# A change to a kernel

A Trainium2 kernel in raw Bass. Each change is traced through the code before it is run; then its result is given, and at the end why.

## The inputs

From the reference program:

~~~python
D_MODEL = 1024
BATCH = 1
SEQ = 256
DEPTH = 2
N_MIXERS = 2
SSM_GROUP = 16
SSM_GROUPS = D_MODEL // SSM_GROUP
SSM_STATE = 64
DT_MIN = 1e-3
DT_MAX = 1e-1
SSM_C_STD = 0.5
SB_HEADS = 16
SB_HEAD_DIM = D_MODEL // SB_HEADS
Q_BLOCK = 128
FFN_HIDDEN = -(-8 * D_MODEL // (3 * 256)) * 256
DEEPNORM_ALPHA = (2 * DEPTH) ** 0.25
DEEPNORM_BETA = (8 * DEPTH) ** -0.25
LN_EPS = 1e-5
N_SSM_LAYERS = (DEPTH + 1) // 2
N_SB_LAYERS = DEPTH // 2
ATT_HEADS = 8
ATT_KV_HEADS = 2
ATT_HEAD_DIM = 64
ATT_GROUP = ATT_HEADS // ATT_KV_HEADS
WINDOW = 128
ATT_BLOCK = 128
ROPE_DIM = ATT_HEAD_DIM // 4
ROPE_THETA = 500000.0
M_HEADS = 4
M_QK_DIM = 64
M_V_DIM = 128
M_CHUNK = 64
D_FF = 4 * D_MODEL
EPS = 1e-6
ATT_Q_W = ATT_HEADS * ATT_HEAD_DIM
ATT_KV_W = ATT_KV_HEADS * ATT_HEAD_DIM
M_QK_W = M_HEADS * M_QK_DIM
M_V_W = M_HEADS * M_V_DIM
IN_WIDTHS = (ATT_Q_W, ATT_KV_W, ATT_KV_W, M_QK_W, M_QK_W, M_V_W, M_V_W, 2 * M_HEADS, 2 * D_MODEL)
D_IN = sum(IN_WIDTHS)
def setup_inputs(seed=0):
    out = dict(first_inputs(seed))
    for name, value in second_inputs(seed + 1).items():
        if name != "x":
            out[name + "_2"] = value
    return out
def setup_inputs(seed=0):
    import zlib
    import numpy as np
    out = dict(_drawn_inputs(seed))
    spreads = {}
    factors = {'ssm_a_re': 8.0,
     'norm_mix_2': 2.983,
     'att_q_norm_2': 8.0,
     'att_k_norm_2': 8.0,
     'att_sinks_2': 5.766,
     'm_head_norm_2': 6.953}
    for name, (base, spread) in spreads.items():
        noise = np.random.default_rng([zlib.crc32(name.encode()), seed]).standard_normal(out[name].shape)
        drawn = base * np.exp(spread * noise) if base else spread * noise
        out[name] = __import__('jax').numpy.asarray(drawn.astype(out[name].dtype))
    for name, factor in factors.items():
        out[name] = (out[name] * factor).astype(out[name].dtype)
    return out
~~~

## The kernel

This version passes the check below. Parts that the changes do not touch are left out, as marked.

~~~python
from contextlib import ExitStack
import numpy as np
import concourse.bass as bass
from concourse import mybir
F32 = mybir.dt.float32
F32R = mybir.dt.float32r
BF16 = mybir.dt.bfloat16
I32 = mybir.dt.int32
ACT = mybir.ActivationFunctionType
ALU = mybir.AluOpType
AX = mybir.AxisListType.X
LN_EXP = "natural_log_exp_and_others"
P = 128
T = 256
D = 1024
KT = D // P
# ... lines 17 to 24 left out
SB_HEADS, HD = 16, 64
# ... lines 26 to 30 left out
_WIDTHS = [("ident", P), ("mean_d", P), ("mean_c", P), ("negtri", P), ("negones", P), ("sb_keep", P), ("sb_mask", P // 2),
           ("win_prev", P // 2), ("win_diag", P // 2), ("m_mask", P // 2), ("ident_half", P // 2), ("mean_h", P),
           ("cos", T), ("sin", T), ("sel_neg", MH * P), ("sel_if", 2 * MH), ("sgn", 8)]
# ... lines 34 to 39 left out
def constants():
# ... lines 41 to 59 left out
    put("mean_h", (i // HD == j // HD).astype(np.float32) / HD)
    rd = HD // 4
    half = rd // 2
    cos, sin = np.ones((P, T), np.float32), np.zeros((P, T), np.float32)
    inv_freq = np.float32(500000.0) ** (-np.arange(0, rd, 2, dtype=np.float32) / np.float32(rd))
    ang = np.arange(T, dtype=np.float32)[None, :] * inv_freq[:, None]
    for b in (0, HD):
        cos[b:b + half], cos[b + half:b + rd] = np.cos(ang), np.cos(ang)
        sin[b:b + half], sin[b + half:b + rd] = -np.sin(ang), np.sin(ang)
    put("cos", cos)
    put("sin", sin)
# ... lines 71 to 86 left out
    def one(self):
        self.n += 1
        return self.n
# ... lines 90 to 98 left out
HYB_ORDER = ("kv", "qa0", "qa1", "oa0", "oa1", "qm", "km", "vm0", "vm1", "g0", "g1", "g2", "g3", "g4", "g5", "g6", "g7")
HYB_COLS = {"kv": 512, "qa": 0, "oa": 1792, "qm": 768, "km": 1024, "vm": 1280, "g": IN_QKVO + IN_IF}
RESIDS = ("ssm_out", "down0", "sb_out", "down1", None, "out0", "ff2_0", "out1", "ff2_1")
SB_ORDER = ("q0", "k0", "q1", "k1", "v0", "q2", "k2", "v1", "q3", "k3", "v2", "v3")
EVICTED = ("copy", "scaled")
def plan(w):
# ... lines 105 to 127 left out
    gs = [Gemm("glu", 8, "kt8", "gated", pair(w["ssm_w_glu"][0], 1), x=0, func=ACT.Sigmoid),
# ... lines 129 to 131 left out
          *[Gemm(name, 1, "kt8", "copy", kt8(w["sb_w_qkv"][0], D * "qkv".index(name[0]) + 256 * int(name[1])), x=2,
                 scale=HD ** -0.5 if name[0] == "q" else 1.0, tokens=name[0] == "v") for name in SB_ORDER],
# ... lines 134 to 168 left out
        before = cnt["hid"]
# ... lines 170 to 189 left out
def stack(nc, w, out):
# ... lines 191 to 193 left out
    with ctx:
# ... lines 195 to 231 left out
        PS = ctx.enter_context(nc.psum_tensor("PS", [P, 8, 512], F32))
# ... lines 233 to 247 left out
        a_count, v_count = Count(), Count()
        sems = {}
        def S(name):
            if name not in sems:
                sems[name] = ctx.enter_context(nc.semaphore(name))
            return sems[name]
        raw_ready = [S(f"raw_ready{s}") for s in range(RING)]
        intra_done = S("intra_done")
        act_step, dve_step = S("act_step"), S("dve_step")
# ... lines 257 to 332 left out
        def early_tensor(pe, n, slot, kts=(0, KT)):
# ... lines 334 to 337 left out
            hi, lo = kt8_view(w_hi, s), kt8_view(w_lo, s)
            for kt in range(*kts):
# ... lines 340 to 343 left out
                for m in range(2):
                    last = three(early_banks(slot)[:, m, 0:T + 2], hi[:, kt, m, :], lo[:, kt, m, :], raw_hi[:, kt, :],
# ... lines 346 to 348 left out
        def gemm_tensor(pe, g, only=None, kts=(0, KT), first=0):
            drained, base = base_of(g)
            begun_early = g.func is ACT.Silu or g.name in SB_ORDER
            def body(idx, k, turn):
# ... lines 353 to 357 left out
                if g.shape == "kt8":
# ... lines 359 to 364 left out
                    hi, lo = kt8_view(w_hi, s), kt8_view(w_lo, s)
# ... lines 366 to 368 left out
                    for kt, m in order:
# ... lines 370 to 378 left out
                        else:
                            last = three(dst, hi[:, kt, m, :], lo[:, kt, m, :], a, b, kt == 0 and m == 0, kt == KT - 1)
                else:
# ... lines 382 to 385 left out
                    lo = w_lo[s][:, :].rearrange("p (k m n) -> p k m n", k=4, m=4)
                    for m in range(4):
                        for kt in range(4):
# ... lines 389 to 391 left out
                            last = three(dst, hi[:, kt, m, :], lo[:, kt, m, :], hid_hi[:, 4 * which + kt, :],
# ... lines 393 to 402 left out
        def resid_first(pe, g, kts=(0, KT)):
# ... lines 404 to 410 left out
            hi, lo = kt8_view(w_hi, s), kt8_view(w_lo, s)
            t0 = 8 if g.half else 0
            for kt in range(*kts):
                pe.wait_ge(hid_done, g.in_hid + (kt // 2 if g.half else kt) + 1)
                for m in range(2):
                    last = three(PS[:, tile_bank(g, m), 0:T], hi[:, kt, m, :], lo[:, kt, m, :], hid_hi[:, t0 + kt, :],
# ... lines 417 to 419 left out
        def resid_blocks(pe, g, idx, j0=0, j1=16):
# ... lines 421 to 424 left out
            for j in range(j0, j1):
# ... lines 426 to 435 left out
                if g.shape == "kt8":
                    hi, lo = kt8_view(w_hi, s)[:, kt, j // KT, :], kt8_view(w_lo, s)[:, kt, j // KT, :]
                else:
                    hi, lo = w_hi[s][:, cols], w_lo[s][:, cols]
                last = three(PS[:, tile_bank(g, t), 0:T], hi, lo, hid_hi[:, t0 + kt, :], hid_lo[:, t0 + kt, :], kt == 0,
# ... lines 441 to 445 left out
        def gemm_scalar(act, g, only=None, part=None):
# ... lines 447 to 480 left out
        def gemm_vector(dve, g, only=None):
            def body(idx, k, turn):
                bank = (g.bank0 + k) % RING
                if g.evac == "gated":
# ... lines 485 to 489 left out
                    lo = hid_lo[:, bass.ds(idx, 1), :].rearrange("p a t -> p (a t)")
# ... lines 491 to 495 left out
                    nc.vector.tensor_tensor(lo, prod[:, 0:T], hi.bitcast(F32), ALU.subtract).then_inc(hid_done, 1)
                elif g.evac == "relu2":
# ... lines 498 to 502 left out
                    lo = hid_lo[:, bass.ds(idx * 2, 2), :].rearrange("p a t -> p (a t)")
# ... lines 504 to 510 left out
                    nc.vector.tensor_tensor(lo, gate_sb[:, k, :], hi.bitcast(F32), ALU.subtract).then_inc(hid_done, 1)
# ... lines 512 to 536 left out
        def mix_vector(dve, g, half):
            dve.wait_ge(sigg_done, 4 * g.layer + 2 * half + 2)
            for q in range(2):
# ... lines 540 to 549 left out
                lo = hid_lo[:, 8 + t:10 + t, :].rearrange("p a t -> p (a t)")
# ... lines 551 to 558 left out
                nc.vector.tensor_tensor(lo, prod[:, :], hi.bitcast(F32), ALU.subtract).then_inc(hid_done, 1)
# ... lines 560 to 628 left out
        def square_pair(act, n, g, q):
            if n < 4:
                if q < 2:
                    act.wait_ge(centred, 3 * n + q + 1)
                else:
                    act.wait_ge(resid_done, g.resid0 + 6)
            elif n == 4:
                act.wait_ge(res_normed, KT * 3 + 2 * q + 2)
            else:
                act.wait_ge(resid_done, g.resid0 + 2 * q + 2)
            if q == 2:
                act.wait_ge(sq_added, 3 * n + 1)
            src = (xn if n < 4 else res)[:, 2 * q:2 * q + 2, :].rearrange("p a t -> p (a t)")
            nc.scalar.activation(sqr[:, min(q, 1), :], src, ACT.Square).then_inc(sq_done, 1)
        def square_tile(act, n, g, t):
            if n == 4:
                act.wait_ge(res_normed, KT * 3 + t + 1)
            else:
                act.wait_ge(resid_done, g.resid0 + t + 1)
            if t == 6:
                act.wait_ge(sq_added, 3 * n + 2)
            src = (xn if n < 4 else res)[:, t, :]
            nc.scalar.activation(sqr[:, 1, T * (t - 6):T * (t - 5)], src, ACT.Square).then_inc(sq_done, 1)
# ... lines 652 to 676 left out
        def normed_pair(act, n, q):
            act.wait_ge(scaled, 4 * n + q + 1)
            for kt in (2 * q, 2 * q + 1):
                nc.scalar.activation(res[:, kt, :], xn[:, kt, :], ACT.Identity, scale=gain(n, kt),
                                     bias=ln_bias(n, kt)).then_inc(res_normed, 1)
            act.wait_ge(res_normed, KT * n + 2 * q + 2)
            if n == 3:
                gained_hi(act, 4, 2 * q)
                gained_hi(act, 4, 2 * q + 1)
            else:
                nc.scalar.activation(x_hi[:, 2 * q:2 * q + 2, :].rearrange("p a t -> p (a t)"),
                                     res[:, 2 * q:2 * q + 2, :].rearrange("p a t -> p (a t)"), ACT.Copy).then_inc(xh_done, 2)
# ... lines 689 to 696 left out
        def early_scalar(act, n, slot):
# ... lines 698 to 701 left out
            if g.evac == "gated":
                gate = early[:, slot, T:2 * T]
                nc.scalar.activation(gate, gate, g.func, bias=bias[1]).then_inc(sig_done, 1)
                return
            dst = hyb_tiles(g) if n == 3 else proj(g, 0).rearrange("p (a t) -> p a t", a=2)
            for m in range(2):
# ... lines 708 to 724 stand in the diff
            last = g.n - 1
            def gained(t):
                act.wait_ge(resid_done, g.resid0 + t + 1)
                gained_hi(act, n, t)
            if g.half:
                nc.scalar.preload_act_table_set(LN_EXP)
                for idx in range(3):
# ... lines 732 to 734 left out
                    if idx < 2:
                        square_pair(act, n, g, idx)
                gained(6)
                gained(7)
                square_pair(act, n, g, 2)
                resid_hi(act, g, last)
                square_tile(act, n, g, 6)
                square_tile(act, n, g, 7)
                norm_scale(act, n)
            elif n < 4:
                tails = {0: 0, 2: 1} if g.shape == "kt8" else {6: 0, 8: 1, 9: 2}
                begin = 1 if g.shape == "kt8" else 5
                for idx in range(begin + 1):
# ... lines 748 to 754 stand in the diff
                for t in range(4):
                    raw_tile_hi(act, g, n, t)
                    if t % 2:
                        square_pair(act, n, g, t // 2)
                resid_hi(act, g, 2 if g.shape == "kt8" else 7)
                raw_tile_hi(act, g, n, 4)
                raw_tile_hi(act, g, n, 5)
                square_pair(act, n, g, 2)
# ... lines 763 to 765 left out
                square_tile(act, n, g, 6)
# ... lines 767 to 769 left out
                square_tile(act, n, g, 7)
                layer_norm_scalar(act, g, n)
            elif n == 6:
                for idx in range(g.n):
# ... lines 774 to 776 left out
                    if idx % 2:
                        t = idx // 2
                        gained(t)
                        if t in (1, 3, 5):
                            square_pair(act, n, g, t // 2)
                        if t >= 6:
                            square_tile(act, n, g, t)
# ... lines 784 to 794 stand in the diff
            dve.wait_ge(dve_step, v_count.one())
            nc.vector.tensor_tensor(prod[:, 0:T], prod[:, 0:T], prod[:, T:2 * T], ALU.add).then_inc(s_done, 1)
        def shifted_tiles(dve, g, n):
            dve.wait_ge(shift_ready, n + 1)
            c = PS[:, 3, 0:T].unsqueeze(1).to_broadcast([P, 2, T])
            for q in range(2):
# ... lines 801 to 804 left out
            ins.then_inc(dve_step, 1)
            dve.wait_ge(dve_step, v_count.one())
        def shifted_tile(dve, g, n, t):
            tile_ready(dve, g, t)
            nc.vector.tensor_tensor(xn[:, t, :], xn[:, t, :], PS[:, tile_bank(g, t), 0:T], ALU.add).then_inc(resid_done, 1)
            if t >= 5:
# ... lines 811 to 821 stand in the diff
                                           op0=ALU.mult, op1=ALU.subtract).then_inc(col_lo_done, 1)
            nc.vector.tensor_tensor(raw_lo[:, :, T + 1], biases, raw_hi[:, :, T + 1].bitcast(F32),
                                    ALU.subtract).then_inc(col_lo_done, 1)
        def raw_tile_lo(dve, n, t):
            dve.wait_ge(raw_hi_done, KT * n + t + 1)
            nc.vector.scalar_tensor_tensor(out=raw_lo[:, t, 0:T], in0=xn[:, t, :], scalar=raw_gain(n, t),
                                           in1=raw_hi[:, t, 0:T].bitcast(F32), op0=ALU.mult,
                                           op1=ALU.subtract).then_inc(raw_lo_done, 1)
        def add_squares(dve, n, i):
            if i < 2:
                dve.wait_ge(sq_done, 5 * n + i + 2)
                nc.vector.tensor_tensor(sqr[:, 0, :], sqr[:, 0, :], sqr[:, 1, :], ALU.add).then_inc(sq_added, 1)
            else:
                nc.vector.tensor_tensor(sqr[:, 0, 0:T], sqr[:, 0, 0:T], sqr[:, 0, T:2 * T], ALU.add).then_inc(sq_added, 1)
            dve.wait_ge(sq_added, 3 * n + i + 1)
        def square_sums(dve, n, first=0, end=3):
            for i in range(first, end):
                add_squares(dve, n, i)
# ... lines 840 to 843 left out
        def layer_norm_vector(dve, g, n):
# ... lines 845 to 852 left out
            def centre(q):
                pair = xn[:, 2 * q:2 * q + 2, :]
                nc.vector.tensor_tensor(pair, pair, twice[0], ALU.subtract).then_inc(dve_step, 1)
                dve.wait_ge(dve_step, v_count.one())
# ... lines 857 to 867 left out
            def split(slot):
                e, idx = early_chunks(n)[slot]
                split_lo(dve, e.c0 + RING, idx, idx)
            def normalised(slot):
                e, idx = early_chunks(n)[slot]
                dve.wait_ge(cols_copied, 2 * n + slot + 1)
                for m in range(2):
                    ins = nc.vector.scalar_tensor_tensor(out=early[:, slot, m * T:(m + 1) * T], in0=dm_sb[:, :],
                                                         scalar=col_sums[:, 2 * slot + m, 0:1],
                                                         in1=early_banks(slot)[:, m, 0:T], op0=ALU.mult, op1=ALU.add)
                ins.then_inc(dve_step, 1)
                dve.wait_ge(dve_step, v_count.one())
# ... lines 880 to 899 stand in the diff
                early_gated(dve, n, 0)
                early_gated(dve, n, 1)
        def early_gated(dve, n, slot):
            g, idx = early_chunks(n)[slot]
            z = idx + g.gated0 + 1
            dve.wait_ge(sig_done, z)
            dve.wait_ge(hid_done, idx + g.hid0)
            nc.vector.scalar_tensor_tensor(out=prod[:, 0:T], in0=early[:, slot, 0:T], scalar=col_sums[:, 2 * slot, 1:2],
                                           in1=early[:, slot, T:2 * T], op0=ALU.add, op1=ALU.mult).then_inc(z_done, 1)
            dve.wait_ge(z_done, z)
            nc.vector.tensor_copy(hid_hi[:, idx, :], prod[:, 0:T]).then_inc(gated_hi, 1)
            dve.wait_ge(gated_hi, z)
            nc.vector.tensor_tensor(hid_lo[:, idx, :], prod[:, 0:T], hid_hi[:, idx, :].bitcast(F32),
                                    ALU.subtract).then_inc(hid_done, 1)
# ... lines 914 to 919 stand in the diff
                        continue
                    if n < 4 and t == 4:
                        shifted_tiles(dve, g, n)
                    if n < 4 and t >= 4:
# ... lines 924 to 934 stand in the diff
                        raw_tile_lo(dve, n, 2 * t - 8)
                        raw_tile_lo(dve, n, 2 * t - 7)
                    if 4 < n < 8:
                        gained_lo(dve, n, t)
                    if t == 5 and n < 8:
                        square_sums(dve, n, 0, 1 if g.half or n < 4 else 3)
                    if t == 6 and n < 4 or t == 7 and g.half:
                        square_sums(dve, n, 1, 3)
# ... lines 943 to 960 left out
        def sb_tensor(pe):
            def chunk(name, part=None):
                gemm_tensor(pe, G[name], kts={None: (0, KT), 0: (0, KT // 2), 1: (KT // 2, KT)}[part])
            def scores(hp):
                pe.wait_ge(act_done, evicted(f"k{hp // 2}"))
                if hp >= 2:
                    pe.wait_ge(w_done, hp - 1)
                q = [qkv[HD * hd:HD * hd + HD, hp, :] for hd in range(2)]
                k = [qkv[HD * hd:HD * hd + HD, 8 + hp, :] for hd in range(2)]
                z = [PS[:, 4 + 2 * (hp % 2) + hd, :] for hd in range(2)]
                for hd in range(2):
                    nc.tensor.matmul(z[hd][:, 0:T], k[hd][:, 0:P], q[hd], start=True, stop=False, skip_group_check=True)
                for hd in range(2):
                    last = nc.tensor.matmul(z[hd][:, T:T + P], k[hd][:, P:T], q[hd][:, P:T], start=False, stop=False,
                                            skip_group_check=True)
                last.then_inc(z_ready, 1)
            def running_sums(hp):
                pe.wait_ge(nl_done, hp + 1)
                for hd in range(2):
                    z = PS[:, 4 + 2 * (hp % 2) + hd, :]
                    nl = sb_nl[hp % 2][:, hd, :]
                    for dst, lhs, rhs in ((z[:, 0:T], C("negtri"), nl[:, 0:T]), (z[:, P:T], C("negones"), nl[:, T:T + P]),
                                          (z[:, T:T + P], C("negtri"), nl[:, T:T + P]), (z[:, 0:P], C16("ident_half"), C16("sb_mask")),
                                          (z[:, T:T + P], C16("ident_half"), C16("sb_mask"))):
                        last = nc.tensor.matmul(dst, lhs, rhs, start=False, stop=True, skip_group_check=True)
                last.then_inc(cum_ready, 1)
            def outputs(hp):
# ... lines 988 to 991 left out
                o = [PS[HD * hd:HD * hd + HD, 3, 0:T] for hd in range(2)]
                h = [HD * (2 * hp + hd) for hd in range(2)]
                wt = [sb_w[hp % 2][:, hd, :] for hd in range(2)]
                for hd in range(2):
                    nc.tensor.matmul(o[hd], v_tok[:, 0, h[hd]:h[hd] + HD], wt[hd][:, 0:T], start=True, stop=False,
                                     skip_group_check=True)
                for hd in range(2):
                    last = nc.tensor.matmul(o[hd][:, P:T], v_tok[:, 1, h[hd]:h[hd] + HD], wt[hd][:, T:T + P], start=False,
# ... lines 1000 to 1034 stand in the diff
            chunk("v2", 1)
            outputs(4)
            running_sums(6)
            chunk("v3", 0)
            outputs(5)
            running_sums(7)
            chunk("v3", 1)
# ... lines 1042 to 1045 left out
        def sb_scalar(act):
            def chunk(name):
                gemm_scalar(act, G[name])
# ... lines 1049 to 1056 left out
                nc.scalar.activation(a[:, :, :], a[:, :, :], ACT.Exp, scale=-1.0).then_inc(act_step, 1)
                a_count.one()
                act.wait_ge(act_step, a_count.n)
                nc.scalar.activation(a[:, :, :], a[:, :, :], ACT.Ln, bias=1.0).then_inc(soft_done, 1)
            def weights(hp):
                act.wait_ge(cum_ready, hp + 1)
                if hp >= 2:
# ... lines 1064 to 1086 stand in the diff
            chunk("v2")
            soft(7)
            weights(6)
            chunk("v3")
            weights(7)
        def sb_vector(dve):
            keep = C("sb_keep").unsqueeze(1).unsqueeze(1).to_broadcast([P, 2, 2, P])
            def chunk(name):
                gemm_vector(dve, G[name])
            def penalties(hp):
                nl = sb_nl[hp % 2]
                dve.wait_ge(soft_done, hp + 1)
                if hp >= 2:
                    dve.wait_ge(cum_ready, hp - 1)
                nc.vector.scalar_tensor_tensor(out=nl[:, :, :], in0=z_banks(hp)[:, :, 0:384], scalar=0.0,
                                               in1=sb_soft[hp % 2][:, :, :], op0=ALU.max, op1=ALU.add).then_inc(dve_step, 1)
                v_count.one()
                dve.wait_ge(dve_step, v_count.n)
                own = nl[:, :, :].rearrange("p a (b k) -> p a b k", b=3)[:, :, 0:3:2, :]
                nc.vector.tensor_tensor(own, own, keep, ALU.mult).then_inc(nl_done, 1)
            def head_pair(hp):
                dve.wait_ge(o_ready, hp + 1)
                o = PS[:, 3, 0:T]
                nc.vector.tensor_copy(hid_hi[:, hp, :], o).then_inc(sb_hi, 1)
# ... lines 1111 to 1132 stand in the diff
            chunk("v2")
            head_pair(4)
            penalties(7)
            head_pair(5)
            chunk("v3")
            head_pair(6)
            head_pair(7)
# ... lines 1140 to 1191 left out
        def s5_loads(sp):
# ... lines 1193 to 1215 left out
            for name in ("att_q_norm_2", "att_k_norm_2"):
                for b in (0, HD):
                    sp.dma_start(vec_rows[at:at + 2, b:b + HD], w[name]).then_inc(ld_vec, 16)
# ... lines 1219 to 1471 left out
        def s5_vector(dve):
# ... lines 1473 to 1543 left out
            for lo, n in ((1, 1), (1, 2), (1, 4)):
                top = lo + n - 1
# ... lines 1546 to 1646 left out
        ztile = sb("ztile", [P, 10, T], "hl", 16 * 4 * T)
# ... lines 1648 to 1650 left out
        qk_rot = sb("qk_rot", [P, 5, T], "xc")
        k_swap = sb("k_swap", [P, T], "xc", 5120)
# ... lines 1653 to 1662 left out
        f_soft, nlf, f_sum, a_row, m_row, e_row = (sb(n, [MH, T], "hh", 8192 + 1024 * i) for i, n in enumerate(
            ("f_soft", "nlf", "f_sum", "a_row", "m_row", "e_row")))
        mx, neg_m, sink_e, p_sum, p_inv, q_inv = (sb(n, [P, 4, 2, 2], "hh", 14336 + 64 * i) for i, n in enumerate(
            ("mx", "neg_m", "sink_e", "p_sum", "p_inv", "q_inv")))
        a_col, m_lim = (sb(n, [P, 2, MH], "hh", 14720 + 32 * i) for i, n in enumerate(("a_col", "m_lim")))
        m_ms, m_den, m_inv, m_inv2, m_rs = (sb(n, [P, 2], "hh", 14784 + 32 * i) for i, n in enumerate(
# ... lines 1669 to 1675 stand in the diff
                                                                       S("ssq_ready"), S("qrs_done"), S("qr_done"))
        gi_done, rows_ready, rows_done, acol_done, lim_done = (S("gi_done"), S("rows_ready"), S("rows_done"),
                                                               S("acol_done"), S("lim_done"))
        s_ready, mx_done, p_done, pn_done, pt_ready, pt_done, ao_ready, ao_hi = (
            S("s_ready"), S("mx_done"), S("p_done"), S("pn_done"), S("pt_ready"), S("pt_done"), S("ao_ready"), S("ao_hi"))
        d_ready, x_done, w_ready, nd_ready, ms_done, u_ready_m, rs_done, hm_done, ht_ready, hm_hi = (
# ... lines 1682 to 1690 left out
        def hyb_tiles(g):
            kind = g.name.rstrip("01234567").rstrip("_").rstrip("01234567")
            buffer, a = {"kv": (ztile, 4), "qa": (ztile, 2 * g.part), "oa": (sig_o, 2 * g.part), "qm": (ztile, 6),
                         "km": (ztile, 8), "g": (sig_g, 2 * g.part)}[kind]
            return buffer[:, a:a + 2, :]
        def hyb_tensor(pe, l):
# ... lines 1697 to 1699 left out
            def chunk(name, part=None):
                gemm_tensor(pe, G[f"{name}_{l}"], kts={None: (0, KT), 0: (0, KT // 2), 1: (KT // 2, KT)}[part])
            def gate_products():
                pe.wait_ge(wif_done, 2)
# ... lines 1704 to 1710 left out
            def keys():
                pe.wait_ge(act_done, evicted(f"kv_{l}"))
                for t in range(2):
                    last = nc.tensor.transpose(PS[:, 5, P * t:P * t + P], ztile[:, 5, P * t:P * t + P], ident)
# ... lines 1715 to 1723 left out
            def query_squares(j):
                pe.wait_ge(qsq_done, 3 * l + 2 + j)
                a = CONST["mean_h"][0]
                for p in (2 * j, 2 * j + 1):
                    for blk in range(2):
                        last = nc.tensor.matmul(PS[:, 3, 4 * p + blk:4 * p + blk + 3:2], qk_buf[:, p, P * blk:P * blk + P],
                                                const[:, a:a + P:HD], start=p + blk == 0, stop=True, **MMr)
                if j == 1:
                    last.then_inc(ssq_ready, 1)
            def row_columns():
                pe.wait_ge(rows_done, l + 1)
                for i, row in enumerate((a_row, e_row)):
                    for t in range(2):
                        at = 2 * MH * i + MH * t
                        nc.tensor.transpose(PS[:, 7, at:at + MH], row[:, P * t:P * t + P], ident[0:MH, 0:MH])
                for t in range(2):
# ... lines 1740 to 1747 stand in the diff
                kv = p // (AP_ // AKV)
                k = [(qk_rot[HD * hd:HD * hd + HD, 4, :] if hd == kv else k_swap[HD * hd:HD * hd + HD, :]) for hd in range(2)]
                s = [PS[:, 4 + hd, :] for hd in range(2)]
                for hd in range(2):
                    nc.tensor.matmul(s[hd][:, 0:P], q[hd][:, 0:P], k[hd][:, 0:P], start=True, stop=False, **MMr)
                for hd in range(2):
                    nc.tensor.matmul(s[hd][:, P:384], q[hd][:, P:T], k[hd], start=False, stop=False, **MMr)
                for hd in range(2):
                    nc.tensor.matmul(s[hd][:, 0:P], C16("ident_half"), C16("win_diag"), start=False, stop=True, **MMr)
                    last = nc.tensor.matmul(s[hd][:, P:384], C16("ident_half"), C16("win_prev", 2), start=False, stop=True, **MMr)
# ... lines 1758 to 1763 stand in the diff
                    for c in range(3):
                        last = nc.tensor.transpose(PS[:, 6 + hd, P * c:P * c + P], a_prob[p % 2][:, hd, P * c:P * c + P], ident)
                last.then_inc(pt_ready, 1)
            def outputs(p):
                pe.wait_ge(pt_done, AP_ * l + p + 1)
                if p >= 1:
                    pe.wait_ge(hid_done, hid0 + p)
                kv = p // (AP_ // AKV)
                o = [PS[HD * hd:HD * hd + HD, 2, 0:T] for hd in range(2)]
                v = [va_tok[:, t, HD * kv:HD * kv + HD] for t in range(2)]
# ... lines 1774 to 1778 left out
            def decays(pair):
# ... lines 1780 to 1790 left out
                q = [ztile[HD * (h % 2):HD * (h % 2) + HD, 6 + pair, :] for h in heads]
                k = [ztile[HD * (h % 2):HD * (h % 2) + HD, 8 + pair, :] for h in heads]
# ... lines 1793 to 1818 left out
            chunk("oa0")
# ... lines 1820 to 1823 left out
            chunk("oa1", 0)
            if l:
                keys()
                gate_rows()
            chunk("oa1", 1)
            if l == 0:
                keys()
                gate_rows()
            chunk("qm", 0)
# ... lines 1833 to 1841 stand in the diff
            transposed(0)
            chunk("vm0", 1)
            outputs(0)
            scores(2)
            chunk("vm1", 0)
            transposed(1)
            chunk("vm1", 1)
            outputs(1)
            scores(3)
# ... lines 1851 to 1877 left out
        def hyb_scalar(act, l):
            mix = G[f"mix{l}"]
            eps = const[:, CONST["sgn"][0] + 3:CONST["sgn"][0] + 4]
            def key_squares():
                act.wait_ge(act_done, evicted(f"kv_{l}"))
                nc.scalar.activation(qk_buf[:, 4, :], ztile[:, 4, :], ACT.Square).then_inc(qsq_done, 1)
            def query_parts(j):
                act.wait_ge(act_done, evicted(f"qa{j}_{l}"))
                z = ztile[:, 2 * j:2 * j + 2, :].rearrange("p a t -> p (a t)")
                nc.scalar.activation(qk_buf[:, 2 * j:2 * j + 2, :].rearrange("p a t -> p (a t)"), z, ACT.Square).then_inc(qsq_done, 1)
                act.wait_ge(qsq_done, 3 * l + 2 + j)
                nc.scalar.activation(z, z, ACT.Identity, scale=q_gain[:, l:l + 1]).then_inc(q_gained, 1)
            def output_gate(j):
                act.wait_ge(act_done, evicted(f"oa{j}_{l}"))
                z = sig_o[:, 2 * j:2 * j + 2, :].rearrange("p a t -> p (a t)")
                nc.scalar.activation(z, z, ACT.Sigmoid).then_inc(sigo_done, 1)
            def split(name):
                gemm_scalar(act, G[f"{name}_{l}"], part=1)
# ... lines 1896 to 1922 left out
            def limits():
                act.wait_ge(rows_ready, l + 1)
                nc.scalar.activation(a_col[:, :, :].rearrange("p t h -> p (t h)"), PS[:, 7, 0:2 * MH], ACT.Copy).then_inc(acol_done, 1)
                nc.scalar.activation(m_lim[:, :, :].rearrange("p t h -> p (t h)"), PS[:, 7, 2 * MH:4 * MH], ACT.Exp).then_inc(lim_done, 1)
                nc.scalar.activation(r_col[:, :], PS[:, 7, 4 * MH:4 * MH + 2], ACT.Copy).then_inc(rcol_done, 1)
# ... lines 1928 to 1966 left out
                nc.scalar.activation(m_rs[:, :], m_inv2[:, :], ACT.Ln, bias=eps, scale=1.0 / P).then_inc(act_step, 1)
                a_count.one()
                act.wait_ge(act_step, a_count.n)
                nc.scalar.activation(m_rs[:, :], m_rs[:, :], ACT.Exp, scale=-0.5).then_inc(rs_done, 1)
            if l == 0:
                for i in range(2):
# ... lines 1973 to 1979 stand in the diff
                query_parts(0)
                query_parts(1)
                split("oa0")
            else:
                split("kv")
                norm_scale(act, 6)
                key_squares()
                split("qa0")
                query_parts(0)
                split("qa1")
                query_parts(1)
                split("oa0")
            values_by_token()
            key_scale()
# ... lines 1994 to 2002 stand in the diff
            split("vm0")
            turned(1)
            probabilities(2)
            split("vm1")
            turned(2)
            probabilities(3)
            split("g0")
# ... lines 2010 to 2013 left out
            split("g1")
# ... lines 2015 to 2017 left out
            split("g2")
# ... lines 2019 to 2022 left out
            split("g3")
            head_scale(1)
            squares(2)
            split("g4")
            head_scale(2)
            squares(3)
            split("g5")
            head_scale(3)
            split("g6")
            split("g7")
# ... lines 2033 to 2035 left out
        def hyb_vector(dve, l):
            V = nc.vector
            mix = G[f"mix{l}"]
            def evict(name):
                g = G[f"{name}_{l}"]
                dve.wait_ge(chunk_done, g.c0 + 1)
                V.tensor_tensor(hyb_tiles(g), PS[:, bank_of(g, 0), :].rearrange("p (a t) -> p a t", a=2),
                                rstd[:, :].unsqueeze(1).to_broadcast([P, 2, T]), ALU.mult).then_inc(act_done, 1)
# ... lines 2044 to 2047 left out
            def evict_tokens(name):
                g = G[f"{name}_{l}"]
                dve.wait_ge(chunk_done, g.c0 + 1)
                dve.wait_ge(rcol_done, l + 1)
# ... lines 2052 to 2056 left out
            def lo(name):
                gemm_vector(dve, G[f"{name}_{l}"])
# ... lines 2059 to 2061 left out
            cos = C("cos").unsqueeze(1).to_broadcast([P, 2, T])
            sin = C("sin").unsqueeze(1).to_broadcast([P, 2, T])
            swap = list(range(8, 16)) + list(range(8)) + list(range(16, 32))
            def rotate(z, out, cs, sn, n, done=None):
                shifted = prod[:, 0:n * T].rearrange("p (a t) -> p a t", t=T)
                V.stream_shuffle(prod[:, 0:n * T], z.rearrange("p a t -> p (a t)"), swap).then_inc(dve_step, 1)
                v_count.one()
                V.tensor_tensor(out, z, cs, ALU.mult).then_inc(dve_step, 1)
                v_count.one()
                dve.wait_ge(dve_step, v_count.n - 1)
                V.tensor_tensor(shifted, shifted, sn, ALU.mult).then_inc(dve_step, 1)
                dve.wait_ge(dve_step, v_count.one())
                turned = V.tensor_tensor(out, out, shifted, ALU.add)
                if done is not None:
                    turned.then_inc(done, 1)
                    return
                turned.then_inc(dve_step, 1)
# ... lines 2079 to 2085 stand in the diff
                V.scalar_tensor_tensor(out=ztile[:, 4, :], in0=ztile[:, 4, :], scalar=column("k_norm", l, 0), in1=qk_buf[:, 4, :],
                                       op0=ALU.mult, op1=ALU.mult).then_inc(dve_step, 1)
# ... lines 2088 to 2095 stand in the diff
                    dve.wait_ge(ld_vec, 16 * N_VEC)
                V.tensor_scalar(nlf[:, :], PS[0:MH, 6, T:2 * T], gate_bias[:, l, 1:2], -1.0, ALU.add, ALU.mult).then_inc(dve_step, 1)
                dve.wait_ge(dve_step, v_count.one())
                V.scalar_tensor_tensor(out=nlf[:, :], in0=nlf[:, :], scalar=0.0, in1=f_soft[:, :], op0=ALU.max,
                                       op1=ALU.add).then_inc(dve_step, 1)
                dve.wait_ge(dve_step, v_count.one())
# ... lines 2102 to 2144 left out
            def head_pair(p):
                n = AP_ * l + p
                dve.wait_ge(ao_ready, n + 1)
                o = PS[:, 2, 0:T]
                V.tensor_copy(hid_hi[:, p, :], o).then_inc(ao_hi, 1)
                dve.wait_ge(ao_hi, n + 1)
                V.tensor_tensor(hid_lo[:, p, :], o, hid_hi[:, p, :].bitcast(F32), ALU.subtract).then_inc(hid_done, 1)
            def weights(h):
# ... lines 2153 to 2156 left out
                V.scalar_tensor_tensor(out=m_w[h % 2][:, :], in0=PS[:, 6 + h % 2, 0:384], scalar=HD ** -0.5,
# ... lines 2158 to 2192 left out
                V.tensor_tensor(hid_lo[:, 4 + h, :], m_out[:, :], hid_hi[:, 4 + h, :].bitcast(F32),
                                ALU.subtract).then_inc(hid_done, 1)
            if l == 0:
                dve.wait_ge(ld_if, 32)
                for i in range(2):
                    at = 64 + 8 * i
# ... lines 2199 to 2205 stand in the diff
                V.memset(vm_tok[:, :, :, P:VA], 1.0).then_inc(ones_done, 1)
                rescale("kv")
                rescale("qa0")
# ... lines 2209 to 2216 stand in the diff
                evict("kv")
                lo("qa0")
                evict("qa0")
                evict("qa1")
                lo("qa1")
# ... lines 2222 to 2233 stand in the diff
            lo("qm")
            evict("km")
            maxima(1)
            lo("km")
            normalise(1)
            evict_tokens("vm0")
            head_pair(0)
            maxima(2)
            lo("vm0")
            normalise(2)
            evict_tokens("vm1")
            head_pair(1)
            maxima(3)
            lo("vm1")
            normalise(3)
            evict("g0")
            head_pair(2)
            lo("g0")
            evict("g1")
            head_pair(3)
            lo("g1")
            weights(0)
            weights(1)
            evict("g2")
            head_norm(0)
            lo("g2")
            weights(2)
            weights(3)
            evict("g3")
            head_norm(1)
            head_out(0)
            lo("g3")
            evict("g4")
            head_norm(2)
            head_out(1)
            lo("g4")
            evict("g5")
            head_norm(3)
            head_out(2)
            lo("g5")
            evict("g6")
            head_out(3)
            lo("g6")
            evict("g7")
            lo("g7")
# ... lines 2279 to 2383 left out
~~~

## The check

Each version is built for the chip and then run in the instruction-level simulator with its race detector on. The run must end, and the outputs must be finite and agree with the reference within bounds. A version can fail by a data race, a semaphore race, a deadlock, NaN or inf, wrong values, a read of memory that it has not written, or a refusal by the build. The simulator fills memory that was never written with NaN and refuses most reads of bytes that still belong to an earlier tile.

## Change 1, to the kernel above

~~~diff
--- before.py
+++ after.py
@@ -708,17 +708,22 @@
                 ins = nc.scalar.activation(dst[:, m, :], early[:, slot, m * T:(m + 1) * T], ACT.Identity, bias=bias[m],
                                            scale=g.scale)
             ins.then_inc(early_set if n == 3 else act_done, 1)
+        def fourth_squares(act):
+            for q in range(3):
+                square_pair(act, 4, None, q)
+            square_tile(act, 4, None, 6)
+            square_tile(act, 4, None, 7)
         def layer_norm_scalar(act, g, n):
             resid_hi(act, g, g.n - 1)
             norm_scale(act, n)
             if n in (0, 2):
                 nc.scalar.preload_act_table(ACT.Silu)
-            normed_pair(act, n, 0)
-            normed_pair(act, n, 1)
+            for q in range(4):
+                normed_pair(act, n, q)
             early_columns(act, n, 0)
-            normed_pair(act, n, 2)
-            normed_pair(act, n, 3)
             early_columns(act, n, 1)
+            if n == 3:
+                fourth_squares(act)
             early_scalar(act, n, 0)
             early_scalar(act, n, 1)
         def resid_scalar(act, g, n):
@@ -748,7 +753,6 @@
                     resid_hi(act, g, idx)
                     if idx == 0:
                         nc.scalar.preload_act_table_set(LN_EXP)
-                    if idx == 1:
                         raw_columns_hi(act, g, n)
                 if g.shape == "col":
                     resid_hi(act, g, 6)
@@ -784,11 +788,6 @@
             else:
                 for idx in range(g.n):
                     resid_hi(act, g, idx)
-        def fourth_squares(act):
-            for q in range(3):
-                square_pair(act, 4, None, q)
-            square_tile(act, 4, None, 6)
-            square_tile(act, 4, None, 7)
         def shift_sum(dve, n):
             s2 = prod[:, :].rearrange("p (a t) -> p a t", a=2)
             nc.vector.tensor_tensor(s2, res[:, 0:2, :], res[:, 2:4, :], ALU.add).then_inc(dve_step, 1)
@@ -811,11 +810,12 @@
                 dve.wait_ge(resid_done, g.resid0 + t + 1)
         def pair_shift(dve, n):
             nc.vector.tensor_tensor(prod[:, T:2 * T], xn[:, 4, :], xn[:, 5, :], ALU.add).then_inc(centred, 1)
-        def raw_columns_lo(dve, g, n):
+        def raw_columns(dve, n):
             if n == 3:
                 for dst, src in ((gain34, 24 + 16), (bias34, 40 + 16)):
                     nc.vector.tensor_tensor(dst[:, :], vec[:, src:src + KT], vec[:, 64:64 + KT], ALU.mult).then_inc(cols_ready, 1)
                 dve.wait_ge(cols_ready, 2)
+        def raw_columns_lo(dve, g, n):
             gains, biases = raw_vectors(n)
             dve.wait_ge(col_hi_done, 2 * n + 2)
             nc.vector.scalar_tensor_tensor(out=raw_lo[:, :, T], in0=gains, scalar=-1.0, in1=raw_hi[:, :, T].bitcast(F32),
@@ -880,20 +880,26 @@
                 both = early[:, slot, :].rearrange("p (a t) -> p a t", a=2)
                 nc.vector.tensor_tensor(both, both, twice[1], ALU.mult).then_inc(early_done, 1)
             centre(0)
+            centre(1)
             dve.wait_ge(rstd_done, n + 1)
             scale(0)
-            centre(1)
             scale(1)
+            centre(2)
             low(0)
-            centre(2)
             scale(2)
+            centre(3)
             low(1)
-            split(0)
-            centre(3)
             scale(3)
             low(2)
             low(3)
+            split(0)
             split(1)
+            if n == 3:
+                add_squares(dve, 4, 0)
+                normalised(0)
+                square_sums(dve, 4, 1, 3)
+                normalised(1)
+                return
             normalised(0)
             normalised(1)
             if n in (0, 2):
@@ -914,6 +920,7 @@
         def resid_vector(dve, g, n):
             last = g.n - 1
             held = 2 if g.shape == "kt8" and n < 4 else last
+            raw_columns(dve, n)
             for idx in range(g.n):
                 for t in range(KT):
                     if g.ends[t][0] != idx:
@@ -924,11 +931,10 @@
                         shifted_tile(dve, g, n, t)
                     else:
                         add_tile(dve, g, t)
-                    if n < 4 and t == 1:
-                        raw_columns_lo(dve, g, n)
                     if n < 4 and t == 3:
                         dve.wait_ge(resid_done, g.resid0 + 4)
                         shift_sum(dve, n)
+                        raw_columns_lo(dve, g, n)
                     if n < 4 and t == 5:
                         pair_shift(dve, n)
                     if n < 4 and t >= 4:
@@ -1000,35 +1006,35 @@
                                             stop=True, skip_group_check=True)
                 last.then_inc(o_ready, 1)
             chunk("q1")
+            chunk("k1")
             scores(0)
-            chunk("k1", 0)
+            chunk("v0", 0)
             scores(1)
-            chunk("k1", 1)
+            chunk("v0", 1)
             running_sums(0)
-            chunk("v0", 0)
+            chunk("q2", 0)
             running_sums(1)
-            chunk("v0", 1)
+            chunk("q2", 1)
             outputs(0)
             scores(2)
-            chunk("q2", 0)
+            chunk("k2", 0)
             outputs(1)
             scores(3)
-            chunk("q2", 1)
+            chunk("k2", 1)
             running_sums(2)
-            chunk("k2", 0)
+            chunk("v1", 0)
             running_sums(3)
-            chunk("k2", 1)
-            scores(4)
-            chunk("v1", 0)
-            scores(5)
             chunk("v1", 1)
             outputs(2)
-            running_sums(4)
+            scores(4)
             chunk("q3", 0)
             outputs(3)
+            scores(5)
+            chunk("q3", 1)
+            running_sums(4)
+            chunk("k3", 0)
             running_sums(5)
-            chunk("q3", 1)
-            chunk("k3")
+            chunk("k3", 1)
             scores(6)
             chunk("v2", 0)
             scores(7)
@@ -1064,23 +1070,23 @@
                     act.wait_ge(o_ready, hp - 1)
                 nc.scalar.activation(sb_w[hp % 2][:, :, :], z_banks(hp)[:, :, 0:384], ACT.Exp).then_inc(w_done, 1)
             chunk("q1")
+            chunk("k1")
             soft(0)
-            chunk("k1")
             soft(1)
+            chunk("v0")
             weights(0)
-            chunk("v0")
             weights(1)
+            chunk("q2")
             soft(2)
-            chunk("q2")
             soft(3)
+            chunk("k2")
             weights(2)
-            chunk("k2")
             weights(3)
+            chunk("v1")
             soft(4)
-            chunk("v1")
             soft(5)
+            chunk("q3")
             weights(4)
-            chunk("q3")
             weights(5)
             chunk("k3")
             soft(6)
@@ -1111,22 +1117,22 @@
                 dve.wait_ge(sb_hi, hp + 1)
                 nc.vector.tensor_tensor(hid_lo[:, hp, :], o, hid_hi[:, hp, :].bitcast(F32),
                                         ALU.subtract).then_inc(hid_done, 1)
+            chunk("q1")
+            chunk("k1")
             penalties(0)
-            chunk("q1")
             penalties(1)
-            chunk("k1")
             chunk("v0")
             head_pair(0)
+            chunk("q2")
             penalties(2)
             head_pair(1)
-            chunk("q2")
             penalties(3)
             chunk("k2")
-            penalties(4)
             chunk("v1")
             head_pair(2)
+            penalties(4)
+            head_pair(3)
             penalties(5)
-            head_pair(3)
             chunk("q3")
             chunk("k3")
             penalties(6)
@@ -1669,7 +1675,8 @@
             ("m_ms", "m_den", "m_inv", "m_inv2", "m_rs")))
         q_gain = sb("q_gain", [P, 2], "misc", 2432)
         r_col = sb("r_col", [P, 2], "hh", 14944)
-        rcol_done, q_gained, sigo_done, wif_done = S("rcol_done"), S("q_gained"), S("sigo_done"), S("wif_done")
+        rcol_done, q_gained, sigo_done, wif_done, k_swapped = (S("rcol_done"), S("q_gained"), S("sigo_done"), S("wif_done"),
+                                                               S("k_swapped"))
         gain_done, ones_done, den_done = S("gain_done"), S("ones_done"), S("den_done")
         if_ready, vtm_ready, va_done, gate_ready = S("if_ready"), S("vtm_ready"), S("va_done"), S("gate_ready")
         qsq_done, qss_ready, krs_done, ssq_ready, qrs_done, qr_done = (S("qsq_done"), S("qss_ready"), S("krs_done"),
@@ -1740,8 +1747,10 @@
                     last = nc.tensor.transpose(PS[:, 7, 4 * MH + t:4 * MH + t + 1], rstd[0:1, P * t:P * t + P], ident[0:1, 0:1])
                 last.then_inc(rows_ready, 1)
             def scores(p):
+                if p in (0, 2):
+                    pe.wait_ge(qr_done, 2 * l + p // 2 + 1)
                 if p == 0:
-                    pe.wait_ge(qr_done, l + 1)
+                    pe.wait_ge(k_swapped, l + 1)
                 else:
                     pe.wait_ge(p_part, 4 * (AP_ * l + p))
                 q = [qk_rot[HD * hd:HD * hd + HD, p, :] for hd in range(2)]
@@ -1758,6 +1767,8 @@
                 last.then_inc(s_ready, 1)
             def transposed(p):
                 pe.wait_ge(pn_done, AP_ * l + p + 1)
+                if p == 0:
+                    pe.wait_ge(rcol_done, l + 1)
                 if p >= 1:
                     pe.wait_ge(pt_done, AP_ * l + p)
                 for hd in range(2):
@@ -1833,9 +1844,9 @@
             query_squares(0)
             chunk("qm", 1)
             query_squares(1)
-            row_columns()
             scores(0)
             chunk("km", 0)
+            row_columns()
             chunk("km", 1)
             scores(1)
             chunk("vm0", 0)
@@ -1973,7 +1984,6 @@
                     nc.scalar.activation(q_gain[:, i:i + 1], column("q_norm", i, 0), ACT.Copy,
                                          scale=HD ** -0.5).then_inc(gain_done, 1)
                 act.wait_ge(gain_done, 2)
-                fourth_squares(act)
                 split("qa1")
                 norm_scale(act, 4)
                 key_squares()
@@ -1994,9 +2004,9 @@
             forget_soft()
             split("oa1")
             query_scale()
-            limits()
             probabilities(0)
             split("qm")
+            limits()
             split("km")
             turned(0)
             probabilities(1)
@@ -2079,7 +2089,7 @@
                 dve.wait_ge(dve_step, v_count.one())
             def queries(j):
                 dve.wait_ge(q_gained, 2 * l + j + 1)
-                rotate(ztile[:, 2 * j:2 * j + 2, :], qk_rot[:, 2 * j:2 * j + 2, :], cos, sin, 2, qr_done if j else None)
+                rotate(ztile[:, 2 * j:2 * j + 2, :], qk_rot[:, 2 * j:2 * j + 2, :], cos, sin, 2, qr_done)
             def keys():
                 dve.wait_ge(act_done, evicted(f"kv_{l}"))
                 dve.wait_ge(krs_done, l + 1)
@@ -2088,8 +2098,7 @@
                 dve.wait_ge(dve_step, v_count.one())
                 rotate(ztile[:, 4:5, :], qk_rot[:, 4:5, :], C("cos").unsqueeze(1), C("sin").unsqueeze(1), 1)
                 V.tensor_copy(k_swap[HD:P, :], qk_rot[0:HD, 4, :])
-                V.tensor_copy(k_swap[0:HD, :], qk_rot[HD:P, 4, :]).then_inc(dve_step, 1)
-                v_count.one()
+                V.tensor_copy(k_swap[0:HD, :], qk_rot[HD:P, 4, :]).then_inc(k_swapped, 1)
             def rows():
                 dve.wait_ge(soft_f, l + 1)
                 if l == 0:
@@ -2199,7 +2208,6 @@
                     V.tensor_tensor(w_if[i][:, :, 0:IN_IF], w_if[i][:, :, 0:IN_IF],
                                     vec[:, at:at + KT].unsqueeze(2).to_broadcast([P, KT, IN_IF]), ALU.mult).then_inc(wif_done, 1)
             if l == 0:
-                square_sums(dve, 4)
                 lo("qa1")
                 dve.wait_ge(rstd_done, 5)
                 dve.wait_ge(early_set, 2)
@@ -2209,8 +2217,9 @@
                 evict("qa1")
                 evict("oa0")
                 gate_parts()
+                queries(0)
+                lo("oa0")
                 keys()
-                lo("oa0")
             else:
                 lo("kv")
                 dve.wait_ge(rstd_done, 7)
@@ -2222,12 +2231,12 @@
                 evict("oa0")
                 lo("oa0")
                 gate_parts()
+                queries(0)
                 keys()
+            evict("oa1")
+            lo("oa1")
+            queries(1)
             rows()
-            queries(0)
-            evict("oa1")
-            queries(1)
-            lo("oa1")
             evict("qm")
             maxima(0)
             normalise(0)
~~~

### Trace

1. Hunks in order.
 - `fourth_squares` moves from `hyb_scalar` into `layer_norm_scalar` for `n == 3` (sqr, `sq_done`). All four `normed_pair` calls now precede both `early_columns`.
 - `raw_columns_hi` runs at `idx == 0` (raw_hi columns).
 - `raw_columns` is split off and called at the start of `resid_vector` (gain34, bias34, `cols_ready`). `raw_columns_lo` moves to `t == 3`.
 - `centre(1)` now runs ahead of `scale(0)`. `split(0)` moves after `low(3)`. Norm-4 sums sit among the `normalised` calls.
 - Three `sb_*` queues are reordered (banks 3 to 7).
 - New semaphore `k_swapped`; `qr_done` rises twice per layer; `transposed(0)` waits `rcol_done`; `row_columns`, `limits`, `rows`, `queries` and `keys` move.

2. Norm 4's squares. Could ACT and Vector block each other? ACT: `early_columns` 0 and 1, then pairs 0 and 1 (`res_normed` 26 and 28), pair 2 waiting `sq_added` 13, tile 6 waiting 14. Vector: `split(1)`, then `add_squares(dve, 4, 0)` waiting `sq_done` 22 and raising 13; `normalised(0)` waiting `cols_copied` 7, already passed in ACT's order; then `i = 1` waits 23 and raises 14, and `i = 2` raises 15. `early_scalar` follows the squares on ACT, and nothing on this path needs it. The chain progresses.

3. Does pair 0 overwrite sqr while norm 3 still uses it? ACT passed `norm_scale(act, 3)` and then waits `scaled`, which Vector raises after `rstd_done`; the norm-3 sums are consumed by then. Within norm 4, `sqr[:, 1, :]` is rewritten only after `sq_added` 13, and by tile 6 only after 14. The removed `square_sums(dve, 4)` supplied the same three increments, so counts stay 13 to 15.

4. `sq_added` 15 now comes before `normalised(1)` reads `early_banks(1)`. Could the PE's norm-4 sum land there? The sum's bank is in left-out lines. Within norm 3 `normalised` reads the early banks after `rstd_done`. No printed line shows a clash. The new `norm_scale(act, 4)` result follows `early_scalar` on ACT, which comes after Vector's early tiles are ready, so the old rstd is no longer needed.

5. Early centring: `centre(1)` writes `xn[:, 2:4, :]` before `rstd_done`. Could ACT still be reading it? Pair 1's square is covered by `dve.wait_ge(sq_done, 5 * n + i + 2)` with i = 0, and tiles 2 and 3 by `raw_tile_lo`'s `raw_hi_done` waits. `centre(2)` and `centre(3)` remain after the rstd wait. Closed.

6. Columns. For n = 3 the two products run before the residual loop, so gain34 precedes ACT's earlier use; `cols_ready` still reaches 2. For other n the call does nothing. `raw_columns_lo` waits `col_hi_done` 2n+2, raised at ACT's idx 0, before the idx-1 work. Its output is only later than before. What raw_hi's bytes held earlier is in left-out allocation lines.

7. `low(3)` precedes `split(0)` on Vector, and all `normed_pair` precede `early_columns(0)` on ACT. Both queues changed the same way, so the order agrees.

8. SB queue, first trips. PE: q1, k1, scores 0, v0, scores 1, sums 0, sums 1. ACT: q1, k1, soft 0, soft 1, v0, weights 0 and 1. Vector: q1, k1, penalties 0 and 1, v0, head 0. Scores 1 comes between v0's halves, before anything needing v0's eviction. Sums 1 needs penalties 1, which needs only soft 1. Progress holds.

9. Middle: scores 2 needs `w_done` 1 on banks 4/5; outputs 1 needs head 0, which follows v0 on Vector; scores 3 needs `w_done` 2. ACT then does soft 2, soft 3, k2, weights 2 and 3. Vector does q2, penalties 2, head 1, penalties 3, k2, v1, head 2. Outputs 2 precedes scores 4 on PE; head 2 waits `o_ready` 3; outputs 3 follows head 2, then scores 5, soft 5, head 3, penalties 5, sums 5. Weights 4 and 5 follow sums 4 and 5, and k3 follows.

10. Last: scores 6 needs k3 and `w_done` 5; scores 7 needs 6. Chunk order remains `SB_ORDER`, so `evicted` counts hold. Reuse of z banks is held by `w_done`, of sb_nl by `cum_ready`, and of sb_w by `o_ready`.

11. Hybrid queries. Now `queries(0)` ends with `qr_done` and no `dve_step` wait, then `keys()` shuffles into prod. Is prod's last reader finished? Before that shuffle `keys` does a multiply with `.then_inc(dve_step, 1)` and `dve.wait_ge(dve_step, v_count.one())`. The Trainium skill states that VectorE is strict FIFO; the kernel likewise increments only on the last of two writes in `normalised`. The wait therefore covers the earlier add. `queries(1)` has the waited end of `keys`' own rotation before it.

12. Counts: layer 0 raises `qr_done` to 1 and 2, layer 1 to 3 and 4. Scores 0 and 2 wait `2 * l + p // 2 + 1` = 1, 2, then 3, 4. Scores 1 uses row 1, written by `queries(0)`. `k_swapped` rises once a layer, and its instruction follows the other copy and the key rotation. `v_count.one()` went away together with the increment it counted.

13. Scores 0 no longer follows `rows`. Which banks lose cover? Scores writes 4 and 5; `rows` reads bank 6. Bank 5's value transposes are read by ACT's `values_by_token()`, which stands before `key_scale()`; `keys` waits `krs_done`, so `k_swapped` implies that read. Bank 6 is next overwritten by `transposed(0)`, which waits `pn_done`, after `rows` on Vector.

14. Bank 7: `row_columns` writes it after km's first half, `limits` reads it, and `transposed(0)` writes it with hd = 1. Moving `limits` past `probabilities(0)` would expose that pair; `pe.wait_ge(rcol_done, l + 1)` waits the last of its three ACT reads. Closed.

15. Deadlock in that stretch: Vector does oa1, queries 1, rows, qm, maxima 0, normalise 0. Rows needs `soft_f`, given before `split("oa1")`. ACT's `probabilities(0)` needs scores and maxima; then `split("qm")`, `limits`. PE reaches `row_columns` with `rows_done` already raised, then km's second half. ACT's km and `turned(0)` follow `limits`. No cycle.

16. Weighing: no printed line yields a fault. The riskiest new access is `transposed(0)` on bank 7 beside the late `limits`, closed by the `rcol_done` wait; next is prod between `queries(0)` and `keys`, closed by the `dve_step` wait. The residual risk is a left-out alias or bank, which would show as a data race. The forecast is that the version passes.

Verdict before the run: it passes the check (chance of passing: 77 in 100).

### Result

The version passed the check. It also gave the right result on a Trainium2 chip.

## Why change 1 passed

A near version failed with a data race:

~~~text
PsumBankConflict: PSUM bank conflict (core 0): PE WRITE(PS) and the earlier Activation READ(PS) both use PSUM bank 7, partitions 0-31, and nothing orders them: the earlier instruction is Activation instruction #480 and engine PE is only synchronized with Activation instructions through #476.
Prior Instruction I-11956 : ACT Activation out=[dt.float32@r_col_162_set:[[2, 128], [1, 2]]] in=[dt.float32@PS_set+3600:[[4096, 128], [1, 2]], 0, 1, 0] func=ActivationFunctionType.Copy  update:S[rcol_done]++1
[cut]
~~~

From that version to this one:

~~~diff
--- before.py
+++ after.py
@@ -1768,4 +1768,6 @@
             def transposed(p):
                 pe.wait_ge(pn_done, AP_ * l + p + 1)
+                if p == 0:
+                    pe.wait_ge(rcol_done, l + 1)
                 if p >= 1:
                     pe.wait_ge(pt_done, AP_ * l + p)
~~~

It could most easily have broken at PSUM bank 7. `limits()` makes three ACT reads of `PS[:, 7, ...]`, and `transposed(0)` later has the PE write `PS[:, 6 + hd, ...]`, bank 7 for `hd = 1`.

Before the change ACT ran `limits()` ahead of `probabilities(0)`, so the wait on `pn_done`, which follows those probabilities, also covered the three reads. The change puts `limits()` after `split("qm")`, behind `probabilities(0)`. `pn_done` then says nothing about it.

The new `pe.wait_ge(rcol_done, l + 1)` restores the order. The near version lacks just that wait. Its message names an ACT `Copy` into `r_col` that updates `rcol_done`, reading `PS_set+3600`: 3600 - 7 × 512 = 16 = 4 × MH, the third read in `limits()`. That read is ACT instruction #480, and the PE was synchronized with ACT only through #476. The PE instruction is not named in the printed part; `transposed(0)` is likely, since adding the wait there removed the fault.

The rule is the message's: two engines in one bank and partition range need an ordering. The Trainium skill's PSUM page agrees by bank and 32-partition quadrant. ScalarE is strict FIFO there, so waiting for the last read covers all three. The passing version also gave the right result on the chip; the near version on a chip: not run.

The trace in hindsight. Step 14 decided it: it found that moving `limits` exposes bank 7 and quoted the closing wait, the very line the near version lacks.

Step 15 claims too much where it says "PE reaches `row_columns` with `rows_done` already raised": no printed line ensures it. The PE gets there after `scores(0)` and half of km, whose printed waits need `queries(0)` and `keys()`, not `rows()`. The wait inside `row_columns`, `pe.wait_ge(rows_done, l + 1)`, does the work. Progress still holds: `rows()` needs earlier work on the printed lines.

Steps 4 (sum bank, `early_scalar`'s waits), 6 (where `col_hi_done` rises) and 9 (`outputs` waiting for heads) rested partly on left-out lines. The pass settles the doubts of steps 4 and 6 for the simulator.

To carry over. When a PSUM read moves later on its engine's queue, past the instruction whose completion used to imply it, look for a wait that covers the read before the next PE write to that bank.
